# A change to a kernel

A Trainium2 kernel in Tile. Each change is traced through the code before it is run; then its result is given, and at the end why.

## The inputs

From the reference program:

~~~python
D_MODEL = 1024
BATCH = 1
SEQ = 512
DEPTH = 2
N_A = DEPTH // 2
N_B = DEPTH - N_A
EPS = 1e-6
D_FF = ((8 * D_MODEL + 3 * 256 - 1) // (3 * 256)) * 256
SSM_EXPAND = 2
D_INNER = SSM_EXPAND * D_MODEL
SSM_HEADDIM = 64
SSM_HEADS = D_INNER // SSM_HEADDIM
SSM_STATE = 128
SSM_GROUPS = 4
SSM_HPG = SSM_HEADS // SSM_GROUPS
CONV_W = 4
SSD_CHUNK = 256
D_XBC = D_INNER + 2 * SSM_GROUPS * SSM_STATE
D_SSM_IN = D_INNER + D_XBC + SSM_HEADS
NSA_HEADS = 16
NSA_KV_HEADS = 4
NSA_GROUP = NSA_HEADS // NSA_KV_HEADS
NSA_HEAD_DIM = 64
CMP_BLOCK = 32
CMP_STRIDE = 16
CMP_HIDDEN = 256
SEL_BLOCK = 64
N_SEL = 16
WINDOW = 512
Q_BLOCK = 128
N_BRANCH = 3
D_NSA_Q = NSA_HEADS * NSA_HEAD_DIM + NSA_HEADS * N_BRANCH
D_KV = 6 * NSA_KV_HEADS * NSA_HEAD_DIM
ROPE_THETA = 500000.0
ROT_DIMS = NSA_HEAD_DIM // 4
kernel_name = "yoco_mamba2_nsa_hybrid"
~~~

The reference program's inputs, by name, type and shape:

~~~text
x: float32 [1, 512, 1024]
c: float32 [1, 1024]
mod_w: float32 [2, 1024, 6144]
mod_b: float32 [2, 6144]
norm_pre_mix: float32 [2, 1024]
norm_post_mix: float32 [2, 1024]
norm_pre_ffn: float32 [2, 1024]
norm_post_ffn: float32 [2, 1024]
ffn_w_in: float32 [2, 1024, 5632]
ffn_w_out: float32 [2, 2816, 1024]
ssm_w_in: float32 [1, 1024, 5152]
ssm_conv_w: float32 [1, 4, 3072]
ssm_conv_b: float32 [1, 3072]
ssm_dt_bias: float32 [1, 32]
ssm_a_log: float32 [1, 32]
ssm_d: float32 [1, 32]
ssm_norm: float32 [1, 2048]
ssm_w_out: float32 [1, 2048, 1024]
kv_norm: float32 [1024]
kv_mod_w: float32 [1024, 2048]
kv_mod_b: float32 [2048]
w_kv: float32 [1024, 1536]
cmp_pos_k: float32 [32, 64]
cmp_w1_k: float32 [2048, 256]
cmp_w2_k: float32 [256, 64]
cmp_pos_v: float32 [32, 64]
cmp_w1_v: float32 [2048, 256]
cmp_w2_v: float32 [256, 64]
nsa_w_q: float32 [1, 1024, 1072]
nsa_w_o: float32 [1, 1024, 1024]
~~~

## The kernel

This version passes the check below. Parts that the changes do not touch are left out, as marked.

~~~python
from contextlib import ExitStack
import numpy as np
import concourse.bass as bass
import concourse.tile as tile
from concourse import mybir
from concourse._compat import with_exitstack
F32 = mybir.dt.float32
F32R = mybir.dt.float32r
BF16 = mybir.dt.bfloat16
I32 = mybir.dt.int32
AF = mybir.ActivationFunctionType
OP = mybir.AluOpType
AX = mybir.AxisListType
P = 128
S = 512
D = 1024
DFF = 2816
KD = D // P
KF = DFF // P
DI = 2048
KI = DI // P
EPS = 1e-6
NEG = -1.0e30
N_ACC = 2
MODS_SSM = (0, 0, 0, 4, 8)
MODS_FFN = (3, 4)
MODS_BEHIND = (40, 41, 42)
PLAIN = 5
FULL = [slice(0, S)]
HALVES = [slice(0, S // 2), slice(S // 2, S)]
def run(steps):
    for _ in steps:
        pass
class Weights:
    def __init__(self, kern, dram, start=0):
        self.kern, self.dram = kern, dram
        self.unit, self.skip, self.left = start // 8, start % 8, 0
        self.queue = []
    def prefetch(self):
        self.queue.append(self.kern.split_unit(self.dram[self.unit]))
        self.unit += 1
    def next(self, count=1):
        if self.left == 0:
            if not self.queue:
                self.prefetch()
            self.hi, self.lo = self.queue.pop(0)
            self.left, self.skip = 8 - self.skip, 0
        i = 8 - self.left
        self.left -= count
        assert self.left >= 0
        return (self.hi[:, i * P:(i + count) * P], self.lo[:, i * P:(i + count) * P])
    def held(self):
        assert self.left == 0
        hi, lo = self.kern.split_unit(self.dram[self.unit], held=True)
        self.unit += 1
        return [(hi[:, i * P:(i + 1) * P], lo[:, i * P:(i + 1) * P]) for i in range(8)]
class Late:
    def __init__(self, kern):
        self.kern, self.flat, self.made = kern, [], {}
    def add(self, x):
        self.flat.append(x)
    def __len__(self):
        return len(self.flat)
    def __getitem__(self, k):
        if k not in self.made:
            m = self.kern.big(dt=F32R)
            self.kern.split(m[:, 0], m[:, 1], self.flat[k])
            self.made[k] = (m[:, 0], m[:, 1])
        return self.made[k]
class Kernel:
    def __init__(self, ctx, tc, a):
        self.tc, self.nc, self.a = tc, tc.nc, a
        pool = lambda name, bufs=1, **kw: ctx.enter_context(tc.tile_pool(name=name, bufs=bufs, **kw))
        self.const = pool("const")
        self.rawp = pool("rawp", 4)
        self.wp = pool("wp", 6)
        self.t2 = pool("t2", 8)
        self.b4 = pool("b4", 33)
        self.small = pool("small", 2)
        self.psum = pool("psum", 3, space=bass.MemoryType.PSUM)
        self.dram = pool("dram", 1, space=bass.MemoryType.DRAM)
    def acc(self):
        return self.psum.tile([P, 512], F32, name="acc", bufs=N_ACC)
    def seg(self):
        return self.psum.tile([P, 512], F32, name="seg", bufs=6 - N_ACC)
    def banks(self, n, i=0):
        if n == 2:
            return [self.acc(), self.acc()] if i == 0 else [self.seg(), self.seg()]
        return [self.acc() for _ in range(min(n, N_ACC))] + [self.seg() for _ in range(n - N_ACC)]
    def mi(self):
        return self.psum.tile([P, 512], F32, name="mi", bufs=2)
    def tmp(self, shape=(P, 512), dt=F32):
        return self.t2.tile(list(shape), dt, name="t2")
    def big(self, shape=(P, 2, 512), dt=F32):
        return self.b4.tile(list(shape), dt, name="b4")
    def split(self, hi, lo, src, bias=None):
        nc = self.nc
        if bias is None:
            nc.scalar.activation(hi, src, AF.Copy)
            nc.vector.tensor_tensor(out=lo, in0=src, in1=hi.bitcast(F32), op=OP.subtract)
        else:
            nc.scalar.activation(hi, src, AF.Identity, bias=bias)
            nc.vector.scalar_tensor_tensor(out=lo, in0=src, scalar=bias, in1=hi.bitcast(F32),
                                           op0=OP.add, op1=OP.subtract)
    def split_unit(self, dram, held=False):
        nc = self.nc
        raw = self.rawp.tile([P, 1024], F32, name="raw")
        nc.sync.dma_start(raw, dram)
        if held:
            hi, lo = self.big((P, 1024), F32R), self.big((P, 1024), F32R)
        else:
            hi, lo = (self.wp.tile([P, 1024], F32R, name="w") for _ in range(2))
        self.split(hi, lo, raw)
        return hi, lo
    def mm3(self, ps, wh, wl, xh, xl, start, stop, more=False):
        nc = self.nc
        nc.tensor.matmul(ps, wh, xh, start=start, stop=False, skip_group_check=more)
        nc.tensor.matmul(ps, wh, xl, start=False, stop=False, skip_group_check=more)
        nc.tensor.matmul(ps, wl, xh, start=False, stop=stop, skip_group_check=more)
    def linear(self, weights, x, ps=None):
        ps = self.acc() if ps is None else ps
        for k, (xh, xl) in enumerate(x):
            wh, wl = weights.next()
            self.mm3(ps, wh, wl, xh, xl, k == 0, k == len(x) - 1)
        return ps
    def product(self, ps, x, w, start):
        for k in range(4):
            ks = slice(k * P, (k + 1) * P)
            self.mm3(ps, w[:, 0, ks], w[:, 1, ks], x[k][0], x[k][1], start and k == 0, k == 3, more=True)
    def factors(self, h, x, ks):
        nc = self.nc
        part = lambda k0, sl: [(h[k][0][:, sl], h[k][1][:, sl]) for k in range(k0 + ks, k0 + ks + 2)]
        for name, k0, sl in (("a11", 0, HALVES[0]), ("a12", 4, HALVES[0]), ("a22", 4, HALVES[1])):
            x.setdefault(name, []).extend(part(k0, sl))
        u = {}
        for name, k0, sl in (("11", 0, HALVES[0]), ("21", 0, HALVES[1]), ("22", 4, HALVES[1]), ("12", 4, HALVES[0])):
            u[name] = self.tmp((P, 2, 256))
            for k, (hi, lo) in enumerate(part(k0, sl)):
                nc.vector.tensor_tensor(out=u[name][:, k], in0=hi.bitcast(F32), in1=lo.bitcast(F32), op=OP.add)
        s1, s2, s3 = (self.tmp((P, 2, 256)) for _ in range(3))
        nc.vector.tensor_tensor(out=s1, in0=u["21"], in1=u["22"], op=OP.add)
        nc.vector.tensor_tensor(out=s2, in0=s1, in1=u["11"], op=OP.subtract)
        nc.vector.tensor_tensor(out=s3, in0=u["11"], in1=u["21"], op=OP.subtract)
        nc.gpsimd.tensor_tensor(out=u["12"], in0=u["12"], in1=s2, op=OP.subtract)
        def done(name, s):
            t = self.big((P, 2, 2, 256), F32R)
            self.split(t[:, 0], t[:, 1], s)
            x.setdefault(name, []).extend((t[:, 0, k], t[:, 1, k]) for k in range(2))
        done("s2", s2)
        done("s3", s3)
        done("s1", s1)
        yield
        done("s4", u["12"])
    def rights(self, dram, i):
        nc = self.nc
        xr, yr = (self.rawp.tile([P, 1024], F32, name="raw") for _ in range(2))
        nc.sync.dma_start(xr, dram[i])
        nc.sync.dma_start(yr, dram[i + 1])
        b11, b12, b21, b22 = xr[:, 0:512], xr[:, 512:1024], yr[:, 0:512], yr[:, 512:1024]
        t1, t2, t3, t4 = (self.st.tile([P, 512], F32, name="st") for _ in range(4))
        nc.gpsimd.tensor_tensor(out=t1, in0=b12, in1=b11, op=OP.subtract)
        nc.gpsimd.tensor_tensor(out=t2, in0=b22, in1=t1, op=OP.subtract)
        nc.gpsimd.tensor_tensor(out=t3, in0=b22, in1=b12, op=OP.subtract)
        nc.gpsimd.tensor_tensor(out=t4, in0=b21, in1=t2, op=OP.subtract)
        out = {}
        for name, src in (("b11", b11), ("b21", b21), ("t2", t2), ("t3", t3), ("t1", t1), ("b22", b22), ("t4", t4)):
            out[name] = (lambda src=src: self.split_half(src))
        return out
    def seven(self, dram, units, x, done, first):
        nc = self.nc
        late = None
        for i in list(units) + [None]:
            if i is not None:
                w = first if i == units[0] else self.rights(dram, i)
                one, two = self.acc(), self.seg()
                pa, pb = self.tmp(), self.tmp((P, 256))
                b1, b2, b3 = one[:, 0:256], two[:, 0:256], two[:, 256:512]
                self.product(b1, x["a11"], w["b11"](), True)
                nc.scalar.activation(pa[:, 0:256], b1, AF.Copy)
                self.product(b3, x["a12"], w["b21"](), True)
                nc.vector.tensor_tensor(out=pa[:, 0:256], in0=pa[:, 0:256], in1=b3, op=OP.add)
            if late is not None:
                j, lw, l1, l2, la, lb = late
                self.product(l1, x["s4"], lw["b22"](), False)
                self.product(l2, x["a22"], lw["t4"](), False)
                nc.vector.tensor_tensor(out=la[:, 256:512], in0=la[:, 256:512], in1=l2, op=OP.add)
                done(j, la, lb, l1)
                late = None
            if i is not None:
                self.product(b1, x["s2"], w["t2"](), False)
                nc.scalar.activation(pa[:, 256:512], b1, AF.Copy)
                self.product(b2, x["s3"], w["t3"](), True)
                self.product(b1, x["s1"], w["t1"](), False)
                nc.scalar.activation(pb, b1, AF.Copy)
                nc.vector.tensor_tensor(out=pb, in0=pb, in1=b2, op=OP.add)
                late = (i, w, b1, b2, pa, pb)
    def split_half(self, src):
        w = self.wp.tile([P, 2, 512], F32R, name="w")
        self.split(w[:, 0], w[:, 1], src)
        return w
    def linear_start(self, weights, x, count, parts):
        pss = self.banks(count)
        ws = [weights.held() for _ in range(count)]
        for sl in parts:
            for ps, w in zip(pss, ws):
                for k, (xh, xl) in enumerate(x):
                    self.mm3(ps[:, sl], w[k][0], w[k][1], xh[:, sl], xl[:, sl], k == 0, k == len(x) - 1)
        return pss
    def mod(self, n, behind=False):
        nc = self.nc
        raw = self.rawp.tile([P, 1024], F32, name="raw")
        nc.sync.dma_start(raw, self.a["mod"][n])
        i = nc.vector.scalar_tensor_tensor(out=raw, in0=raw, scalar=1.0, in1=self.cs, op0=OP.mult, op1=OP.mult,
                                           accum_out=self.modc[:, n:n + 1])
        if behind:
            self.tc.keep_in_program_order(i)
        nc.vector.tensor_tensor(out=self.modc[:, n:n + 1], in0=self.modc[:, n:n + 1],
                                in1=self.col("mod_b", n), op=OP.add)
    def mod_cols(self, first):
        return self.modc[:, first:first + KD]
    def col(self, name, i=0, n=1):
        o = VEC[name][0] + i
        return self.vec[:, o:o + n]
    def scale_cols(self, gain, mod0, plus):
        o = self.const.tile([P, KD], F32, name=f"sc_{gain[0]}_{gain[1]}")
        self.nc.vector.scalar_tensor_tensor(out=o, in0=self.mod_cols(mod0), scalar=float(plus),
                                            in1=self.col(gain[0], gain[1], KD), op0=OP.add, op1=OP.mult)
        return o
    def rsqrt(self, sums, n):
        nc = self.nc
        w = sums.shape[-1]
        v = self.small.tile([P, 4], F32, name="v")[:, 0:w]
        nc.vector.tensor_scalar(v, sums, -0.5 / n, -0.5 * EPS, op0=OP.mult, op1=OP.add)
        y0 = self.small.tile([P, 4], I32, name="y0")[:, 0:w]
        nc.vector.tensor_scalar(y0, v.bitcast(I32), -0.5, 519526879.0, op0=OP.mult, op1=OP.add)
        y = y0.bitcast(F32)
        t = self.small.tile([P, 4], F32, name="t")[:, 0:w]
        for i in range(3):
# ... lines 239 to 244 left out
            y2 = self.small.tile([P, 4], F32, name="y2")[:, 0:w]
# ... lines 246 to 248 left out
    def rstd(self, sums, n):
        nc = self.nc
        ps = self.mi()
        for t in range(4):
            nc.tensor.matmul(ps[:, t:t + 1], sums[:, t * P:(t + 1) * P], self.ones[:, 0:1], start=True, stop=True)
        y = self.rsqrt(ps[:, 0:4], n)
        ps = self.mi()
        for t in range(4):
            nc.tensor.transpose(ps[:, t * P:(t + 1) * P], y[:, t:t + 1].to_broadcast([P, P]), self.ident)
        return ps
    def unit_rows(self, x, out):
        nc = self.nc
        n = len(x)
        s = self.small.tile([P, 4], F32, name="sx", bufs=4)[:, 0:n]
# ... lines 263 to 274 left out
    def turned(self, xn, k, count=1):
        ps = self.mi()
        n = len(xn)
        for j in range(count):
            for t in range(n):
                at = (j * n + t) * P
                self.nc.tensor.transpose(ps[:, at:at + P], xn[t][:, (k + j) * P:(k + j + 1) * P], self.ident)
        return [ps[:, j * n * P:(j + 1) * n * P] for j in range(count)]
    def modulate(self, h, src, scale, shift, k, sl):
        nc = self.nc
        u = self.tmp((P, sl.stop - sl.start))
        if k % 2:
            nc.vector.tensor_scalar(u, src, scale[:, k:k + 1], shift[:, k:k + 1], op0=OP.mult, op1=OP.add)
        else:
            nc.scalar.activation(u, src, AF.Identity, scale=scale[:, k:k + 1], bias=shift[:, k:k + 1])
        self.split(h[k][0][:, sl], h[k][1][:, sl], u)
    def rows(self, cols):
        nc = self.nc
        o = self.big((P, D))
        for i in range(2):
            ps = self.mi()
            for j in range(4):
                nc.tensor.transpose(ps[:, j * P:(j + 1) * P], cols[:, 4 * i + j:4 * i + j + 1].to_broadcast([P, P]),
                                    self.ident)
            nc.scalar.activation(o[:, i * 512:(i + 1) * 512], ps, AF.Copy)
        return o
    def pairs(self, n):
        out = []
        for _ in range(n):
            t = self.big(dt=F32R)
            out.append((t[:, 0], t[:, 1]))
        return out
    def mm3_rows(self, ps, x, t, wh, wl, start, stop):
        nc = self.nc
        ts = slice(t * P, (t + 1) * P)
        nc.tensor.matmul(ps, x[0][:, ts], wh, start=start, stop=False)
        nc.tensor.matmul(ps, x[0][:, ts], wl, start=False, stop=False)
        nc.tensor.matmul(ps, x[1][:, ts], wh, start=False, stop=stop)
    def project_out(self, dram, x, x_src, gain, x_dst, first=None, after=None, mods=(), held=()):
        nc = self.nc
        nk = len(x)
        row = self.rows(gain)
        sq = self.small.tile([P, 2, 4], F32, name="sq")
        yg = [None] * 4
        def evacuate(ps, t, c):
            junk = self.tmp()
            nc.scalar.activation(junk, ps, AF.Square, accum_out=sq[:, c, t:t + 1])
            if yg[t] is None:
                yg[t] = self.big((P, D))
            cs = slice(512 * c, 512 * c + 512)
            nc.vector.tensor_tensor(out=yg[t][:, cs], in0=ps, in1=row[:, cs], op=OP.mult)
        cols = [0, 1]
        if first is not None:
            cols = [1]
            weights = Weights(self, dram)
            pss = first
            for k in range(nk):
                wh, wl = weights.next(4)
                for t in range(4):
                    self.mm3_rows(pss[t], x[k], t, wh, wl, k == 0, k == nk - 1)
                if k < len(mods):
                    self.mod(mods[k])
            for t in range(4):
                evacuate(pss[t], t, 0)
        xin = self.load_x(x_src)
        held = list(held)
        for i in range(2):
            if first is not None:
                weights = Weights(self, dram, 4 * nk)
            elif i == 0:
                held += [self.split_unit(dram[k], held=True) for k in range(len(held), nk)]
            ts = [2 * i, 2 * i + 1]
            pss = self.banks(2, i) if first is not None else self.banks(4, i)
            apart = nk if held else 6
            kept = []
            for k in range(nk):
                for ci, c in enumerate(cols):
                    if held:
                        wh, wl = (w[:, 512 * c:512 * c + 512] for w in held[k])
                    else:
                        wh, wl = weights.next(4)
                    if k >= nk - apart:
                        kept.append((k, ci, wh, wl))
                        continue
                    for t in ts:
                        self.mm3_rows(pss[2 * ci + t - ts[0]], x[k], t, wh, wl, k == 0, k == nk - 1)
            for t in ts:
                for k, ci, wh, wl in kept:
                    self.mm3_rows(pss[2 * ci + t - ts[0]], x[k], t, wh, wl, k == 0, k == nk - 1)
                for ci, c in enumerate(cols):
                    evacuate(pss[2 * ci + t - ts[0]], t, c)
            for part in ([t] for t in ts) if after is None else [ts]:
                lo, hi = part[0], part[-1] + 1
                s = self.small.tile([P, 2], F32, name="s")[:, 0:hi - lo]
                nc.vector.tensor_tensor(out=s, in0=sq[:, 0, lo:hi], in1=sq[:, 1, lo:hi], op=OP.add)
                rs = self.rsqrt(s, D)
                for t in part:
                    for cs in [slice(0, D)] if after is not None else [slice(0, 512), slice(512, D)]:
                        nc.vector.scalar_tensor_tensor(out=xin[t][:, cs], in0=yg[t][:, cs], scalar=rs[:, t - lo:t - lo + 1],
                                                       in1=xin[t][:, cs], op0=OP.mult, op1=OP.add)
                        nc.sync.dma_start(x_dst[t][:, cs], xin[t][:, cs])
            if after is not None:
                xn = [yg[t] for t in ts]
                self.unit_rows([xin[t] for t in ts], xn)
                after(xn, HALVES[i])
    def constants(self, places, name):
        t = self.big((P, sum(n for _, n in places.values())))
        self.nc.sync.dma_start(t, self.a[name])
        return lambda key: t[:, places[key][0]:places[key][0] + places[key][1]]
    def load_x(self, src):
        out = []
        for t in range(4):
            out.append(self.big((P, D)))
            self.nc.sync.dma_start(out[t], src[t])
        return out
    def x_scratch(self, name):
        return self.dram.tile([4, P, D], F32, name=name)
    def run(self, out):
        nc = self.nc
        a = self.a
        self.vec = self.const.tile([P, NVEC], F32, name="vec")
        self.modc = self.const.tile([P, 112], F32, name="modc")
        self.ident = self.const.tile([P, P], F32, name="ident")
        self.identb = self.const.tile([P, P], BF16, name="identb")
        self.ones = self.const.tile([P, P], F32, name="ones")
        crow = self.rawp.tile([P, D], F32, name="raw")[0:1]
        self.cs = self.big((P, D))
        nc.sync.dma_start(crow, a["c"])
        x = self.load_x(a["x"])
        nc.scalar.dma_start(self.ident, a["ident"])
        nc.scalar.dma_start(self.vec, a["vec"])
        nc.gpsimd.memset(self.ones, 1.0)
        nc.vector.tensor_copy(out=self.identb, in_=self.ident)
        for i in range(2):
            ps = self.mi()
            nc.tensor.matmul(ps, self.ones[0:1, :], crow[:, i * 512:(i + 1) * 512], start=True, stop=True)
            nc.scalar.activation(self.cs[:, i * 512:(i + 1) * 512], ps, AF.Silu)
        xa, xb, xc = (self.x_scratch(n) for n in ("xa", "xb", "xc"))
        h = self.mamba(x, a["x"], xa)
        h = self.ffn(0, h, xa, xb)
        h = self.nsa(h, xb, xc)
        self.ffn(1, h, xc, out)
    def before(self, gain, mod0, keep=None):
        h, scales = [], []
        def after(xn, sl):
            if not h:
                h.extend(self.pairs(KD))
                scales.append(self.scale_cols(gain, mod0 + 8, 1.0))
            scale = scales[0]
            for k in range(0, KD, 2):
                src = self.turned(xn, k, 2)
                for j in range(2):
                    self.modulate(h, src[j], scale, self.mod_cols(mod0), k + j, sl)
                    if keep is not None:
                        self.nc.scalar.activation(keep[k + j][:, sl], src[j], AF.Copy)
        return h, after
    def ffn(self, i, h, x_src, x_dst):
        nc = self.nc
        win = Weights(self, self.a[f"ffn_in{i}"])
        mods = [] if i else list(range(40, 112))
        start, each = MODS_FFN
        mid = []
        pss = self.linear_start(win, h, 6, HALVES)
        if i:
            return self.ffn_seven(win, h, pss, x_src, x_dst)
        for f in range(KF):
            pa, pb = pss[2 * f:2 * f + 2] if f < 3 else (self.linear(win, h), self.linear(win, h))
            s = self.tmp()
            nc.scalar.activation(s, pa, AF.Silu)
            nc.vector.tensor_tensor(out=s, in0=s, in1=pb, op=OP.mult)
            m = self.big(dt=F32R)
            self.split(m[:, 0], m[:, 1], s)
            mid.append((m[:, 0], m[:, 1]))
            if f >= start:
                for j in mods[(f - start) * each:(f - start + 1) * each]:
                    self.mod(j, j in MODS_BEHIND)
        gain = self.scale_cols(("post_ffn", 8 * i), 48 * i + 40, 0.0)
        first = [self.seg() for _ in range(4)]
        keep = [self.big() for _ in range(KD // 2)]
        keep = [keep[k // 2][:, k % 2] for k in range(KD)]
        h, after = self.before(("kv_norm", 0), 96, keep)
        self.project_out(self.a["ffn_out0"], mid, x_src, gain, x_dst, first, after)
        return h, keep
    def ffn_seven(self, win, h, pss, x_src, x_dst):
        nc = self.nc
        mid = Late(self)
        flat = []
        def tile(f):
            if f % 2 == 0:
                flat.append(self.big())
            return flat[f // 2][:, f % 2]
        def start(f, pa, pb):
            s = self.tmp()
            nc.scalar.activation(s, pa, AF.Silu)
            m = tile(f)
            nc.vector.tensor_tensor(out=m, in0=s, in1=pb, op=OP.mult)
            mid.add(m)
        es = ExitStack()
        self.st = es.enter_context(self.tc.tile_pool(name="seven", bufs=5))
        x, dram, units = {}, self.a["ffn_in1"], range(2 * PLAIN, 2 * KF, 2)
        engines = mybir.EngineType
        with self.tc.manual_schedule(engines={engines.Activation, engines.DVE, engines.Pool}):
            a = self.factors(h, x, 0)
            next(a)
            win.prefetch()
            start(0, *pss[0:2])
            win.prefetch()
            b = self.factors(h, x, 2)
            next(b)
            start(1, *pss[2:4])
            win.prefetch()
            start(2, *pss[4:6])
            run(a)
            win.prefetch()
            run(b)
            pss = [self.linear(win, h) for _ in range(2)]
            first = self.rights(dram, units[0])
            start(3, *pss)
            pss = [self.linear(win, h) for _ in range(2)]
            for name in ("b11", "b21"):
                w = first[name]()
                first[name] = lambda w=w: w
            start(4, *pss)
        def done(i, a, b, b1):
            nc.scalar.activation(a, a, AF.Silu)
            m = tile(i // 2)
            nc.vector.tensor_tensor(out=m[:, 0:256], in0=a[:, 0:256], in1=b1, op=OP.mult)
            nc.vector.tensor_tensor(out=m[:, 256:512], in0=a[:, 256:512], in1=b, op=OP.mult)
            mid.add(m)
        with es:
            self.seven(dram, units, x, done, first)
        gain = self.scale_cols(("post_ffn", 8), 48 + 40, 0.0)
        return self.project_out(self.a["ffn_out1"], mid, x_src, gain, x_dst, [self.seg() for _ in range(4)])
    def conv(self, ps, j):
        nc = self.nc
        t = self.tmp()
        nc.scalar.activation(t, ps, AF.Identity, scale=self.col("conv_w", 3 * 24 + j), bias=self.col("conv_b", j))
        for i in (1, 2, 3):
            nc.vector.scalar_tensor_tensor(out=t[:, i:S], in0=ps[:, 0:S - i], scalar=self.col("conv_w", (3 - i) * 24 + j),
                                           in1=t[:, i:S], op0=OP.mult, op1=OP.add)
        return t
    def steps(self, ps, c):
        nc = self.nc
        t = self.tmp((32, 512))
        nc.scalar.activation(t, ps[0:32, :], AF.Identity, bias=self.col("dt_bias")[0:32])
        yield
# ... lines 521 to 537 left out
        dt = self.keep.tile([P, 4, 32], F32, name="dt")
        nc.vector.scalar_tensor_tensor(out=dt.rearrange("p b h -> p (b h)"), in0=p, scalar=2.0, in1=m,
                                       op0=OP.mult, op1=OP.add)
        al = self.keep.tile([P, 32], F32, name="al")
        src = self.a["a_log"]
        nc.sync.dma_start(al, bass.AP(tensor=src.tensor, offset=src.offset, ap=[[0, P], [1, 32]]))
        nc.scalar.activation(al, al, AF.Exp)
        da = self.tmp((P, 4, 32))
        for b in range(4):
            nc.vector.scalar_tensor_tensor(out=da[:, b], in0=dt[:, b], scalar=-1.0, in1=al, op0=OP.mult, op1=OP.mult)
        ps = self.mi()
        tri = c("tri")
# ... lines 550 to 559 left out
        self.nacs = self.keep.tile([P, 4, 32], F32, name="nacs")
        nc.vector.tensor_scalar(self.nacs, acs, -1.0, None, op0=OP.mult)
        self.tdt = self.keep.tile([P, 2, 32], F32, name="tdt")
# ... lines 563 to 569 left out
        at = self.tmp((32, 512))
        nc.scalar.activation(at, pt[0:32, :], AF.Copy)
        self.acsd = self.dram.tile([32, S], F32, name="acsd")
        nc.sync.dma_start(self.acsd, at)
        self.dt = dt
    def mamba(self, x, x_src, x_dst):
        nc = self.nc
        with ExitStack() as es:
            self.keep = es.enter_context(self.tc.tile_pool(name="ssm", bufs=1))
# ... lines 579 to 583 left out
            scale = self.const.tile([P, KD], F32, name="sc_first")
# ... lines 585 to 595 left out
            def split_group(g):
                for u in yn[g]:
                    m = self.big(dt=F32R)
                    self.split(m[:, 0], m[:, 1], u)
                    xo.append((m[:, 0], m[:, 1]))
# ... lines 601 to 640 left out
    def gate(self, w, h, out, ps=None):
        ps = self.linear(w, h, ps)
        self.nc.scalar.activation(out, ps, AF.Silu)
        return out
    def exponents(self, hd, c):
        nc = self.nc
        e = self.big((P, 768))
        nc.sync.dma_start(e[:, 0:512], self.acsd[hd:hd + 1, :].to_broadcast([P, 512]))
        v = e[:, 0:512].rearrange("p (k b l) -> p k b l", k=2, b=2)
        mask = c("mask_t")[:, None, :].to_broadcast([P, 2, P])
        nc.gpsimd.tensor_tensor(out=e[:, 512:768].rearrange("p (k l) -> p k l", k=2), in0=v[:, :, 1], in1=mask,
                                op=OP.add)
        nc.gpsimd.tensor_tensor(out=v[:, :, 0], in0=v[:, :, 0], in1=mask, op=OP.add)
        return e
    def ssd(self, g, bt, ct, xs, w, h, c, zs):
# ... lines 656 to 693 left out
        st = self.tmp()
        nc.scalar.activation(st, ps, AF.Copy)
        ssq = self.small.tile([P, 512], F32, name="ssq")
# ... lines 697 to 738 left out
    def rope(self, ps, factor, flat, out):
        nc = self.nc
        nc.scalar.activation(flat, ps, AF.Copy, scale=factor)
        yield
        sw = self.tmp()
        nc.vector.stream_shuffle(out=sw, in_=flat, mask=ROT_SWAP)
        nc.gpsimd.tensor_tensor(out=sw, in0=sw, in1=self.sin, op=OP.mult)
        r = self.tmp()
        nc.vector.tensor_tensor(out=r, in0=flat, in1=self.cos, op=OP.mult)
        yield
        nc.vector.tensor_tensor(out=r, in0=r, in1=sw, op=OP.add)
        hl = self.big(dt=F32R)
        nc.scalar.activation(hl[:, 0], r, AF.Copy)
        yield
        nc.vector.tensor_tensor(out=hl[:, 1], in0=r, in1=hl[:, 0].bitcast(F32), op=OP.subtract)
        out(hl)
    def compress_in(self, ps, t, t2):
        nc = self.nc
        d = self.tmp((P, 2, 256))
        nc.scalar.activation(d, ps.rearrange("p (i two) -> p two i", two=2), AF.Copy)
        for i in range(2):
            for par in range(2):
                nc.sync.dma_start(t2[64 * par:64 * par + 64, 2 * t + i], d[64 * i:64 * i + 64, par])
    def compress_blocks(self, t2, which):
        nc = self.nc
        pe = self.col("pe_" + which, 0, 16)
        win = t2.rearrange("p h (c r) -> p r h c", r=8)
        out = []
        for g in range(2):
            hi = self.big((P, 8, 4, 32), F32R)
            lo = self.big((P, 8, 4, 32), F32R)
            nc.gpsimd.memset(hi[:, :, 1:4, 31:32].bitcast(F32), 0.0)
            nc.gpsimd.memset(lo[:, :, 1:4, 31:32].bitcast(F32), 0.0)
            self.split(hi[:, :, :, 0:31], lo[:, :, :, 0:31], win[:, :, :, g:g + 31])
            self.split(hi[:, :, 0, 31], lo[:, :, 0, 31], pe[:, 8 * g:8 * g + 8])
            out += [(hi[:, r].rearrange("p h c -> p (h c)"), lo[:, r].rearrange("p h c -> p (h c)")) for r in range(8)]
        return out
    def compress(self, blocks, which, c):
# ... lines 777 to 779 left out
        for r, (hi, lo) in enumerate(blocks):
            wh, wl = weights.next(2)
            self.mm3(ps[:, 0:256], hi, lo, wh, wl, r == 0, r == 15)
        hid = self.tmp((P, 256))
        nc.vector.tensor_copy(out=hid, in_=ps[:, 0:256])
        ps = self.mi()
        for b in range(2):
            nc.tensor.matmul(ps[:, b * P:(b + 1) * P], hid[:, b * P:(b + 1) * P], c("add_pe"), start=True, stop=True)
        ht = self.tmp((P, 2, P))
        nc.scalar.activation(ht.rearrange("p a b -> p (a b)"), ps[:, 0:256], AF.Silu)
        return ht
    def nsa(self, came, x_src, x_dst):
        nc = self.nc
        hk, xt = came
        with ExitStack() as es:
            keep = self.keep = es.enter_context(self.tc.tile_pool(name="att", bufs=1))
            c = self.constants(CST_A, "cst_a")
            self.mask_q = keep.tile([P, P], BF16, name="mask_q")
            nc.vector.tensor_copy(out=self.mask_q, in_=c("mask_q"))
            rot = self.big()
            self.cos, self.sin = rot[:, 0], rot[:, 1]
            nc.sync.dma_start(self.cos, self.a["cos"])
            nc.sync.dma_start(self.sin, self.a["sin"])
            w2 = keep.tile([P, 2, 192], F32, name="w2")
            nc.sync.dma_start(w2, self.a["cmp2"])
            kc = keep.tile([P, 4, 64], F32, name="kc")
            nc.gpsimd.memset(kc, 0.0)
            w = Weights(self, self.a["kv"])
            pss = self.linear_start(w, hk, 6, HALVES)
            tile = lambda: pss.pop(0) if pss else self.linear(w, hk)
            t2 = {}
            for which in "kv":
                t2[which] = self.big((P, 4, 256))
                for t in range(2):
                    self.compress_in(tile(), t, t2[which])
            ks = [[self.big(dt=F32R) for _ in range(2)] for _ in range(4)]
            for br in range(2):
                for t in range(2):
                    def spread(hl, br=br, t=t):
                        for i in range(2):
                            for part in range(2):
                                for half in range(2):
                                    nc.sync.dma_start(ks[2 * t + i][part][64 * half:64 * half + 64, br].bitcast(F32),
                                                      hl[64 * i:64 * i + 64, part].bitcast(F32))
                    run(self.rope(tile(), 1.0, self.tmp(), spread))
            blocks = {which: self.compress_blocks(t2[which], which) for which in "kv"}
            pv = self.banks(4)
            for k in range(KD):
                wh, wl = w.next(4)
                for b in range(4):
                    bs = slice(b * P, (b + 1) * P)
                    self.mm3(pv[b], hk[k][0][:, bs], hk[k][1][:, bs], wh, wl, k == 0, k == KD - 1)
            vt = []
            for b in range(4):
                if b % 2 == 0:
                    v2 = self.big()
                nc.scalar.activation(v2[:, b % 2], pv[b], AF.Copy)
                vt.append(v2[:, b % 2])
            scale = self.scale_cols(("pre_mix", 8), 48 + 8, 1.0)
            h = self.pairs(KD)
            for k in range(KD):
                self.modulate(h, xt[k], scale, self.mod_cols(48), k, FULL[0])
            w = Weights(self, self.a["q"])
            ps = self.linear(w, h)
            gt = self.tmp((64, 512))
            nc.scalar.activation(gt, ps[0:64], AF.Copy)
            ps = self.mi()
            for b in range(4):
                nc.tensor.transpose(ps[:, b * 64:(b + 1) * 64], gt[:, b * P:(b + 1) * P], self.ident[0:64, 0:64])
            gates = keep.tile([P, 4, 64], F32, name="gates")
# ... lines 850 to 854 left out
            def queries(t):
                if t % 2 == 0:
                    flats[t // 2] = self.big()
                ps = self.acc()
                for k, (xh, xl) in enumerate(h):
                    wh, wl = w.next()
                    self.mm3(ps, wh, wl, xh, xl, k == 0, k == KD - 1)
                    yield
                yield from self.rope(ps, 0.125, flats[t // 2][:, t % 2], lambda hl: qs.update({t: hl}))
# ... lines 864 to 875 left out
            vc = self.big((P, 4, 2, P))
            nc.gpsimd.memset(vc, 0.0)
            rep = self.big((P, 2, 4, 4, 32))
            for b in range(2):
# ... lines 880 to 894 left out
            def av(t, b):
                if b == order[0]:
                    pos[t] = self.acc()
                self.weigh(pos[t], p.pop((t, b)), vt, t, b, b == order[0])
                if b == order[-1]:
                    nc.tensor.matmul(pos[t], vc[:, t // 2, t % 2], pcs[t // 2], start=False, stop=True,
                                     skip_group_check=True)
                    m = self.big(dt=F32R)
                    self.split(m[:, 0], m[:, 1], pos.pop(t))
                    o.append((m[:, 0], m[:, 1]))
# ... lines 905 to 944 left out
    def compressed(self, flat, kc, gates, kv, c, o):
        nc = self.nc
        add = c("cmp_add").rearrange("p (b c) -> p b c", c=32)
# ... lines 948 to 958 left out
        m = self.small.tile([P, 16], F32, name="cm")
# ... lines 960 to 965 left out
        d = self.small.tile([P, 4, 4], F32, name="cd")
# ... lines 967 to 977 left out
    def scores(self, q, ks, t, b):
# ... lines 979 to 982 left out
        nm = self.small.tile([P, 4], F32, name="nm", bufs=4)
        d = self.small.tile([P, 4], F32, name="d", bufs=4)
# ... lines 985 to 1012 left out
        return {"p": p, "d": d}
    def normalise(self, unit, gates, t, b):
        nc = self.nc
        d = unit["d"]
        nc.vector.reciprocal(d, d)
        g = gates[:, b, 6 * t:6 * t + 6].rearrange("p (i r) -> p i r", r=3)[:, :, 1:3]
        nc.vector.tensor_tensor(out=d.rearrange("p (i r) -> p i r", r=2), in0=d.rearrange("p (i r) -> p i r", r=2),
                                in1=g, op=OP.mult)
        for i, p in enumerate(unit["p"]):
            nc.vector.tensor_scalar(p, p, d[:, i:i + 1], None, op0=OP.mult)
    def turn_over(self, unit, b, part):
        nc = self.nc
        n = (b + 1) * P
# ... lines 1026 to 1047 left out
        return out
    def weigh(self, po, unit, vt, t, b, first):
        bs = slice(b * P, (b + 1) * P)
        kv = t // 2
        for r in range(2):
            for a in range(b + 1):
                for i in range(2):
                    self.nc.tensor.matmul(po[64 * i:64 * i + 64, bs],
                                          vt[a][:, r * 256 + kv * 64:r * 256 + kv * 64 + 64],
                                          unit["w"][2 * i + r][:, a * P:(a + 1) * P],
                                          start=first and r == 0 and a == 0, stop=True,
                                          skip_group_check=True)
@with_exitstack
def trunk(ctx, tc, a, out):
    Kernel(ctx, tc, a).run(out)
ROT_SWAP = list(range(8, 16)) + list(range(0, 8)) + list(range(16, 32))
def _places(items):
    at, o = {}, 0
    for name, n in items:
        at[name] = (o, n)
        o += n
    return at, o
VEC, NVEC = _places([("mod_b", 112), ("pre_mix", 16), ("post_mix", 16), ("pre_ffn", 16), ("post_ffn", 16),
                     ("kv_norm", 8), ("conv_w", 96), ("conv_b", 24), ("ssm_norm", 16), ("ssm_d", 16),
                     ("dt_bias", 1), ("pe_k", 16), ("pe_v", 16)])
CST_M, _ = _places([("tri", 128), ("mask_t", 128)])
CST_A, _ = _places([("mask_q", 128), ("add_pe", 128), ("cmp_add", 128), ("cmp_ok", 128)])
# ... lines 1075 to 1089 left out
    return np.eye(P, dtype=np.float32), m, q, np.concatenate([cos, cos]), np.concatenate([sin, sin])
def _cols(v):
    return np.ascontiguousarray(v).reshape(-1, P).T
def _blocks(w, order):
    k, n = w.shape
    b = w.reshape(k // P, P, n // P, P).transpose(0, 2, 1, 3)
    i = np.array(order)
    b = b[i[:, 0], i[:, 1]]
    return np.ascontiguousarray(b.reshape(-1, 8, P, P).transpose(0, 2, 1, 3)).reshape(-1, P, 8 * P)
def _plain(w, tiles=None):
    k, n = w.shape[0] // P, w.shape[1] // P
    return _blocks(w, [(i, j) for j in (range(n) if tiles is None else tiles) for i in range(k)])
def _halves(w):
    return _blocks(w, [(k, n) for c in range(2) for k in range(w.shape[0] // P) for n in range(4 * c, 4 * c + 4)])
def _rows(w, width):
    k, n = w.shape
    per = 1024 // n
    return np.ascontiguousarray(w.reshape(k // P // per, per, P, n).transpose(0, 2, 1, 3)).reshape(-1, P, 1024)
def prepare(i):
    g = {k: np.asarray(v) for k, v in i.items()}
    r = {"c": g["c"], "a_log": g["ssm_a_log"].reshape(1, 32)}
    r["x"] = g["x"][0].reshape(4, P, D)
    r["mod"] = np.concatenate([g["mod_w"][0].T, g["mod_w"][1].T, g["kv_mod_w"].T]).reshape(112, P, D)
    vec = [_cols(g["mod_b"].reshape(-1)), _cols(g["kv_mod_b"])]
    for n in ("norm_pre_mix", "norm_post_mix", "norm_pre_ffn", "norm_post_ffn", "kv_norm"):
        vec.append(_cols(g[n].reshape(-1)))
    vec += [_cols(g["ssm_conv_w"][0].reshape(-1)), _cols(g["ssm_conv_b"][0]), _cols(g["ssm_norm"][0])]
    vec += [_cols(np.repeat(g["ssm_d"][0], 64)), np.tile(g["ssm_dt_bias"][0], 4)[:, None]]
    for n in "kv":
        vec.append(g["cmp_pos_" + n].reshape(16, P).T)
    r["vec"] = np.ascontiguousarray(np.concatenate(vec, 1))
    r["ident"], r["cst_m"], r["cst_a"], r["cos"], r["sin"] = _constants()
    w = g["ssm_w_in"][0]
    z, xbc, dt = w[:, :DI], w[:, DI:DI + 3072], w[:, DI + 3072:]
    w = np.concatenate([np.tile(dt, (1, 4)), z, xbc], 1)
    tiles = [0]
    for q in range(4):
        tiles += [17 + 16 + q, 17 + 20 + q] + [17 + 4 * q + j for j in range(4)] + [1 + 4 * q + j for j in range(4)]
    r["ssm_in"] = _blocks(w, [(k, n) for k in range(KD) for n in tiles[:6]]
                          + [(k, n) for n in tiles[6:] for k in range(KD)])
    r["ssm_out"] = _halves(g["ssm_w_out"][0])
    for j in range(2):
        n = PLAIN if j else KF
        order = [(k, t) for f in range(n) for t in (f, KF + f) for k in range(KD)]
        order += [(k, t) for f in range(n, KF) for h in range(2) for t in (f, KF + f) for k in range(4 * h, 4 * h + 4)]
        r[f"ffn_in{j}"] = _blocks(g["ffn_w_in"][j], order)
        r[f"ffn_out{j}"] = _halves(g["ffn_w_out"][j])
    w = g["w_kv"]
    k = _plain(w, [0, 1, 2, 3, 4, 5, 8, 9])
    v = _rows(np.concatenate([w[:, 768:1024], w[:, 1280:1536]], 1), 512)
    r["kv"] = np.concatenate([k, v])
    w = g["nsa_w_q"][0]
    gate = w[:, D:]
    r["q"] = _plain(np.concatenate([gate, gate, gate[:, :32], w[:, :D]], 1))
    r["o"] = _blocks(g["nsa_w_o"][0], [(k, n) for k in range(KD) for n in range(KD)])
    for n in "kv":
        r["cmp1_" + n] = _rows(g["cmp_w1_" + n], 256)
# ... lines 1147 to 1149 left out
def kernel(**inputs):
    import concourse.bacc as bacc
    from concourse.bass_utils import run_bass_kernel_spmd
    arrays = {f"in_{k}_dram": v for k, v in prepare(inputs).items()}
    nc = bacc.Bacc("TRN2", target_bir_lowering=False, num_devices=1)
    a = {k[3:-5]: nc.dram_tensor(k, v.shape, F32, kind="ExternalInput").ap() for k, v in arrays.items()}
    out = nc.dram_tensor("out_0_dram", (4, P, D), F32, kind="ExternalOutput").ap()
    with tile.TileContext(nc) as tc:
        trunk(tc, a, out)
    r = run_bass_kernel_spmd(nc, [arrays], core_ids=[0])
    return np.asarray(r.results[0]["out_0_dram"]).reshape(1, S, D)
~~~

## The check

Each version is built for the chip and then run in the instruction-level simulator with its race detector on. The run must end, and the outputs must be finite and agree with the reference within bounds. A version can fail by a data race, a semaphore race, a deadlock, NaN or inf, wrong values, a read of memory that it has not written, or a refusal by the build. The simulator fills memory that was never written with NaN and refuses most reads of bytes that still belong to an earlier tile. Tile gives a tile its slot at its first write; tiles of one tag take their slots in the order in which the code first writes them, while other ready work may be reordered; a deadlock over slots is found when the kernel is built.

## Change 1, to the kernel above

~~~diff
--- before.py
+++ after.py
@@ -23,8 +23,9 @@
 NEG = -1.0e30
 N_ACC = 2
 MODS_SSM = (0, 0, 0, 4, 8)
-MODS_FFN = (3, 4)
-MODS_BEHIND = (40, 41, 42)
+MODS_IN = (*range(40, 48), *range(96, 112), 48, 49)
+MODS_OUT = tuple(range(50, 83))
+MODS_KV = tuple(range(83, 96))
 PLAIN = 5
 FULL = [slice(0, S)]
 HALVES = [slice(0, S // 2), slice(S // 2, S)]
@@ -138,10 +139,10 @@
             for k, (hi, lo) in enumerate(part(k0, sl)):
                 nc.vector.tensor_tensor(out=u[name][:, k], in0=hi.bitcast(F32), in1=lo.bitcast(F32), op=OP.add)
         s1, s2, s3 = (self.tmp((P, 2, 256)) for _ in range(3))
-        nc.vector.tensor_tensor(out=s1, in0=u["21"], in1=u["22"], op=OP.add)
-        nc.vector.tensor_tensor(out=s2, in0=s1, in1=u["11"], op=OP.subtract)
+        nc.vector.tensor_tensor(out=s1, in0=u["22"], in1=u["21"], op=OP.subtract)
+        nc.vector.scalar_tensor_tensor(out=s2, in0=s1, scalar=-1.0, in1=u["11"], op0=OP.mult, op1=OP.subtract)
         nc.vector.tensor_tensor(out=s3, in0=u["11"], in1=u["21"], op=OP.subtract)
-        nc.gpsimd.tensor_tensor(out=u["12"], in0=u["12"], in1=s2, op=OP.subtract)
+        nc.vector.scalar_tensor_tensor(out=u["12"], in0=u["12"], scalar=-1.0, in1=s2, op0=OP.mult, op1=OP.subtract)
         def done(name, s):
             t = self.big((P, 2, 2, 256), F32R)
             self.split(t[:, 0], t[:, 1], s)
@@ -154,14 +155,15 @@
     def rights(self, dram, i):
         nc = self.nc
         xr, yr = (self.rawp.tile([P, 1024], F32, name="raw") for _ in range(2))
+        t2, t3, t4 = (self.st.tile([P, 512], F32, name="st") for _ in range(3))
         nc.sync.dma_start(xr, dram[i])
         nc.sync.dma_start(yr, dram[i + 1])
-        b11, b12, b21, b22 = xr[:, 0:512], xr[:, 512:1024], yr[:, 0:512], yr[:, 512:1024]
-        t1, t2, t3, t4 = (self.st.tile([P, 512], F32, name="st") for _ in range(4))
-        nc.gpsimd.tensor_tensor(out=t1, in0=b12, in1=b11, op=OP.subtract)
-        nc.gpsimd.tensor_tensor(out=t2, in0=b22, in1=t1, op=OP.subtract)
-        nc.gpsimd.tensor_tensor(out=t3, in0=b22, in1=b12, op=OP.subtract)
-        nc.gpsimd.tensor_tensor(out=t4, in0=b21, in1=t2, op=OP.subtract)
+        nc.sync.dma_start(t3, dram[i][:, 512:1024])
+        nc.gpsimd.dma_start(xr[:, 512:1024], dram[i][:, 0:512], accum_op=OP.add)
+        nc.gpsimd.dma_start(t3, dram[i + 1][:, 512:1024], accum_op=OP.add)
+        b11, t1, b21, b22 = xr[:, 0:512], xr[:, 512:1024], yr[:, 0:512], yr[:, 512:1024]
+        nc.gpsimd.tensor_tensor(out=t2, in0=b22, in1=t1, op=OP.add)
+        nc.gpsimd.tensor_tensor(out=t4, in0=b21, in1=t2, op=OP.add)
         out = {}
         for name, src in (("b11", b11), ("b21", b21), ("t2", t2), ("t3", t3), ("t1", t1), ("b22", b22), ("t4", t4)):
             out[name] = (lambda src=src: self.split_half(src))
@@ -206,14 +208,12 @@
                 for k, (xh, xl) in enumerate(x):
                     self.mm3(ps[:, sl], w[k][0], w[k][1], xh[:, sl], xl[:, sl], k == 0, k == len(x) - 1)
         return pss
-    def mod(self, n, behind=False):
+    def mod(self, n):
         nc = self.nc
         raw = self.rawp.tile([P, 1024], F32, name="raw")
         nc.sync.dma_start(raw, self.a["mod"][n])
-        i = nc.vector.scalar_tensor_tensor(out=raw, in0=raw, scalar=1.0, in1=self.cs, op0=OP.mult, op1=OP.mult,
-                                           accum_out=self.modc[:, n:n + 1])
-        if behind:
-            self.tc.keep_in_program_order(i)
+        nc.vector.scalar_tensor_tensor(out=raw, in0=raw, scalar=1.0, in1=self.cs, op0=OP.mult, op1=OP.mult,
+                                       accum_out=self.modc[:, n:n + 1])
         nc.vector.tensor_tensor(out=self.modc[:, n:n + 1], in0=self.modc[:, n:n + 1],
                                 in1=self.col("mod_b", n), op=OP.add)
     def mod_cols(self, first):
@@ -334,6 +334,7 @@
                     self.mm3_rows(pss[t], x[k], t, wh, wl, k == 0, k == nk - 1)
                 if k < len(mods):
                     self.mod(mods[k])
+            mods = mods[nk:]
             for t in range(4):
                 evacuate(pss[t], t, 0)
         xin = self.load_x(x_src)
@@ -358,6 +359,9 @@
                         continue
                     for t in ts:
                         self.mm3_rows(pss[2 * ci + t - ts[0]], x[k], t, wh, wl, k == 0, k == nk - 1)
+                if mods and i and k % 2 == 0:
+                    self.mod(mods[0])
+                    mods = mods[1:]
             for t in ts:
                 for k, ci, wh, wl in kept:
                     self.mm3_rows(pss[2 * ci + t - ts[0]], x[k], t, wh, wl, k == 0, k == nk - 1)
@@ -431,32 +435,7 @@
     def ffn(self, i, h, x_src, x_dst):
         nc = self.nc
         win = Weights(self, self.a[f"ffn_in{i}"])
-        mods = [] if i else list(range(40, 112))
-        start, each = MODS_FFN
-        mid = []
         pss = self.linear_start(win, h, 6, HALVES)
-        if i:
-            return self.ffn_seven(win, h, pss, x_src, x_dst)
-        for f in range(KF):
-            pa, pb = pss[2 * f:2 * f + 2] if f < 3 else (self.linear(win, h), self.linear(win, h))
-            s = self.tmp()
-            nc.scalar.activation(s, pa, AF.Silu)
-            nc.vector.tensor_tensor(out=s, in0=s, in1=pb, op=OP.mult)
-            m = self.big(dt=F32R)
-            self.split(m[:, 0], m[:, 1], s)
-            mid.append((m[:, 0], m[:, 1]))
-            if f >= start:
-                for j in mods[(f - start) * each:(f - start + 1) * each]:
-                    self.mod(j, j in MODS_BEHIND)
-        gain = self.scale_cols(("post_ffn", 8 * i), 48 * i + 40, 0.0)
-        first = [self.seg() for _ in range(4)]
-        keep = [self.big() for _ in range(KD // 2)]
-        keep = [keep[k // 2][:, k % 2] for k in range(KD)]
-        h, after = self.before(("kv_norm", 0), 96, keep)
-        self.project_out(self.a["ffn_out0"], mid, x_src, gain, x_dst, first, after)
-        return h, keep
-    def ffn_seven(self, win, h, pss, x_src, x_dst):
-        nc = self.nc
         mid = Late(self)
         flat = []
         def tile(f):
@@ -471,7 +450,8 @@
             mid.add(m)
         es = ExitStack()
         self.st = es.enter_context(self.tc.tile_pool(name="seven", bufs=5))
-        x, dram, units = {}, self.a["ffn_in1"], range(2 * PLAIN, 2 * KF, 2)
+        x, dram, units = {}, self.a[f"ffn_in{i}"], range(2 * PLAIN, 2 * KF, 2)
+        mods = [] if i else list(MODS_IN)
         engines = mybir.EngineType
         with self.tc.manual_schedule(engines={engines.Activation, engines.DVE, engines.Pool}):
             a = self.factors(h, x, 0)
@@ -495,16 +475,27 @@
                 w = first[name]()
                 first[name] = lambda w=w: w
             start(4, *pss)
-        def done(i, a, b, b1):
+        def done(unit, a, b, b1):
             nc.scalar.activation(a, a, AF.Silu)
-            m = tile(i // 2)
-            nc.vector.tensor_tensor(out=m[:, 0:256], in0=a[:, 0:256], in1=b1, op=OP.mult)
-            nc.vector.tensor_tensor(out=m[:, 256:512], in0=a[:, 256:512], in1=b, op=OP.mult)
+            m = tile(unit // 2)
+            for part, v in ((m[:, 0:256], b1), (m[:, 256:512], b)):
+                at = a[:, 0:256] if v is b1 else a[:, 256:512]
+                nc.vector.scalar_tensor_tensor(out=part, in0=at, scalar=-1.0, in1=v, op0=OP.mult, op1=OP.mult)
             mid.add(m)
+            for _ in range(1 + unit // 2 % 2):
+                if mods:
+                    self.mod(mods.pop(0))
         with es:
             self.seven(dram, units, x, done, first)
-        gain = self.scale_cols(("post_ffn", 8), 48 + 40, 0.0)
-        return self.project_out(self.a["ffn_out1"], mid, x_src, gain, x_dst, [self.seg() for _ in range(4)])
+        gain = self.scale_cols(("post_ffn", 8 * i), 48 * i + 40, 0.0)
+        first = [self.seg() for _ in range(4)]
+        if i:
+            return self.project_out(self.a["ffn_out1"], mid, x_src, gain, x_dst, first)
+        keep = [self.big() for _ in range(KD // 2)]
+        keep = [keep[k // 2][:, k % 2] for k in range(KD)]
+        h, after = self.before(("kv_norm", 0), 96, keep)
+        self.project_out(self.a["ffn_out0"], mid, x_src, gain, x_dst, first, after, MODS_OUT)
+        return h, keep
     def conv(self, ps, j):
         nc = self.nc
         t = self.tmp()
@@ -804,6 +795,7 @@
             nc.sync.dma_start(w2, self.a["cmp2"])
             kc = keep.tile([P, 4, 64], F32, name="kc")
             nc.gpsimd.memset(kc, 0.0)
+            mods = list(MODS_KV)
             w = Weights(self, self.a["kv"])
             pss = self.linear_start(w, hk, 6, HALVES)
             tile = lambda: pss.pop(0) if pss else self.linear(w, hk)
@@ -822,6 +814,7 @@
                                     nc.sync.dma_start(ks[2 * t + i][part][64 * half:64 * half + 64, br].bitcast(F32),
                                                       hl[64 * i:64 * i + 64, part].bitcast(F32))
                     run(self.rope(tile(), 1.0, self.tmp(), spread))
+                    self.mod(mods.pop(0))
             blocks = {which: self.compress_blocks(t2[which], which) for which in "kv"}
             pv = self.banks(4)
             for k in range(KD):
@@ -829,6 +822,8 @@
                 for b in range(4):
                     bs = slice(b * P, (b + 1) * P)
                     self.mm3(pv[b], hk[k][0][:, bs], hk[k][1][:, bs], wh, wl, k == 0, k == KD - 1)
+                for _ in range(1 if k else 2):
+                    self.mod(mods.pop(0))
             vt = []
             for b in range(4):
                 if b % 2 == 0:
@@ -1129,7 +1124,7 @@
                           + [(k, n) for n in tiles[6:] for k in range(KD)])
     r["ssm_out"] = _halves(g["ssm_w_out"][0])
     for j in range(2):
-        n = PLAIN if j else KF
+        n = PLAIN
         order = [(k, t) for f in range(n) for t in (f, KF + f) for k in range(KD)]
         order += [(k, t) for f in range(n, KF) for h in range(2) for t in (f, KF + f) for k in range(4 * h, 4 * h + 4)]
         r[f"ffn_in{j}"] = _blocks(g["ffn_w_in"][j], order)
~~~

### Trace

1. Hunks in order.
- Constants: `MODS_IN`, `MODS_OUT`, `MODS_KV` replace `MODS_FFN`, `MODS_BEHIND`.
- `factors`: signs of s1, s2, s4; s4 moves from Pool to DVE (tag t2).
- `rights`: three `st` tiles instead of four; two accumulating DMAs on the gpsimd queue into xr[:, 512:1024] and t3.
- `mod`: ordering argument removed.
- `project_out`: leftover `mods` run in pass i=1 (tag raw, modc).
- `ffn`: both layers take the seven-product path; `done` multiplies by -1 and runs mods.
- `nsa`: 13 mods in the kv part, so `self.cs` (tag b4) lives longer.
- `prepare`: `n = PLAIN` for both layers.

2. Does the sign algebra hold? Old form: S1=a21+a22, S2=S1-a11, S3=a11-a21, S4=a12-S2; T1=b12-b11, T2=b22-T1, T3=b22-b12, T4=b21-T2. Negate a12, a22, b12 and b21. The true product keeps column 1 and negates column 2. Then S1=a21-a22, which is minus the new s1, and T1=-(b11+b12), which is minus the new t1, so s1·t1 agrees. The new s2=-s1-a11=S2 and t2=b22+t1=T2. S3 is unchanged and t3=b22+b12. The new s4=-a12-s2=S4, against b22. The P4 term is (-a22)·(-(b21+t2))=a22·t4, and P2 is a12·b21. All seven agree.

3. Are the negated outputs the ones corrected? `l1` and `pb` hold C12 and C22, both negated; `la` holds C11 and C21, both positive. Silu is applied to `a`, and `scalar=-1.0` multiplies by `b1` and `b`. The selection `v is b1` takes a[:, 0:256] with b1 and a[:, 256:512] with b. Signs close. Each such instruction has one PSUM input.

4. Do the accumulating DMAs produce the right operands? xr[:, 512:1024] receives b12 by the full xr load, then adds `dram[i][:, 0:512]`, giving b11+b12. t3 receives b12, then adds `dram[i + 1][:, 512:1024]`, giving b12+b22. Both are F32 to F32 on gpsimd; the Trainium skill's DMA page allows accumulate only on SWDGE. That page also warns that an accumulate beside another access to the same bytes can lose data, and that queue order gives no order. Here each accumulate touches a tile already written by a sync DMA, so Tile records the overlap and places the completion wait. `b11` reads bytes 0..2047 of xr, disjoint from the accumulated half. Pool's t2 read of t1 and ACT's t3 read follow through the same tile tracking. Each row is 512 elements, one run, and no destination is repeated.

5. Can the `st` tag lock? Three tiles per unit, first written in the order t3, t2, t4. At the next unit's writes only the old t4 must remain: 1+3=4 of 5 slots. Room remains on a first, middle (f=12) and last (f=21) trip.

6. Can the raw tag lock now that xr lives until the t1 split and yr until the late b22 split? Writes run xr(i+1), yr(i+1), then mods from `done(i)`. By then all reads of xr(i) and yr(i) precede in code. Two pending new tiles plus at most two mod tiles make 4 of 4. A mod tile needs only its DMA, cs and DVE, so it frees itself; xr(i+2) follows.

7. Count the mods. Units are 10,12,..,42: f=5..21, 17 trips. Odd f run 2 (9×2=18), even f run 1 (8), 26 in total. `MODS_IN` holds 8+16+2=26. `MODS_OUT` holds 33: 22 in the first pass, then `mods[nk:]` leaves 11, and k=0,2,..,20 is 11 trips. `MODS_KV` holds 13: 4 after ropes, then 2+7. Together they cover 40..111 exactly.

8. Is each written before its reader is coded? post_ffn needs 40..47: first in `MODS_IN`. kv_norm needs 96..111: also there. The nsa modulation needs 48..63: 48,49 in `MODS_IN`, 50..63 in the first pass of `MODS_OUT`. The post-mix and ffn1 columns from 64 to 95 are written before the end of the kv loop, ahead of their consumers. No stale column is read.

9. Does cs overfill b4 (33)? At the start of ffn0: h 8, held 12, cs 1, factors 8, flat 3 makes 32 even with no release. Seven: 8+8+11+1=28. Output projection: mid 22, row 1, yg 4, xin 4, cs 1 makes 32.

10. `after` for half 0 then wants h 8 and keep 4, total 44. Does that lock? Their writers wait, while the i=1 matmuls are ready. The junk tile of i=1 is behind the `modulate` tiles in tag t2, so evacuation is blocked. But with `first`, t=2 and t=3 have separate seg banks, so both finish all matmuls without evacuation and release the 22 mid tiles. The new i=1 mods take only raw slots. The wait resolves.

11. nsa with cs: hk 8, xt 4, c 1, rot 1, cs 1, t2 2, ks 8 is 25. The k blocks make 29, t2[k] leaves 28; the v blocks make 32, then 31. Two v2 tiles give 33 at most, after pv has released hk. The held 12 fall away once their matmuls finish: 15+12+2=29 before ks, and ks waits on matmuls already ready. cs frees after the last mod, which needs no b4 slot.

12. Space: the seven pool is 5×2 KiB and opens in ffn0 after the ssm pool closes, with the same standing pools as in ffn1, where it already fits. t2 in `factors` is 7, then 1+7=8 of 8, unchanged; s4 in place on DVE is emitted before its split.

13. Weight layout: 6 held units and 4 prefetches consume 10 = 2·PLAIN, and `range(2 * PLAIN, 2 * KF, 2)` begins there for both layers. `n = PLAIN` matches.

14. The lines of `mamba`, `ssd` and others are left out, so their use of `mods` or removed names is not settled here. The removed ordering on mods 40..42 concerned scheduling only; data waits come from Tile.

15. Weighing: no fault found. The riskiest new access is the accumulate into xr[:, 512:1024] straight after the sync load; it is closed by the tracked overlap on the tile written by `nc.sync.dma_start(xr, dram[i])`. The tightest place is b4 in ffn0 and nsa, 32 to 33 of 33, closed by matmuls that need no new b4 tile. The forecast is a pass, with residual risk in slot order.

Verdict before the run: it passes the check (chance of passing: 80 in 100).

### Result

The version passed the check.

## Why change 1 passed

A near version read memory that it had not written, or went out of bounds:

~~~text
RuntimeError: Attempt to read data for sbuf tensor modc_79 (id: 7) accessed memory that's partially uninitialized
~~~

From that version to this one:

~~~diff
--- before.py
+++ after.py
@@ -24,7 +24,7 @@
 N_ACC = 2
 MODS_SSM = (0, 0, 0, 4, 8)
-MODS_IN = (*range(40, 48), *range(96, 112), 48)
-MODS_OUT = tuple(range(49, 82))
-MODS_KV = tuple(range(82, 96))
+MODS_IN = (*range(40, 48), *range(96, 112), 48, 49)
+MODS_OUT = tuple(range(50, 83))
+MODS_KV = tuple(range(83, 96))
 PLAIN = 5
 FULL = [slice(0, S)]
@@ -823,5 +823,5 @@
                     bs = slice(b * P, (b + 1) * P)
                     self.mm3(pv[b], hk[k][0][:, bs], hk[k][1][:, bs], wh, wl, k == 0, k == KD - 1)
-                if mods:
+                for _ in range(1 if k else 2):
                     self.mod(mods.pop(0))
             vt = []
~~~

The easiest place to break is the hand-counted share of the modulation columns. The `nsa` part calls `self.mod(mods.pop(0))` once after each of four ropes, then eight times over `k` plus one extra from `for _ in range(1 if k else 2)`. That is 4+2+7 = 13, the length of `MODS_KV = tuple(range(83, 96))`.

The near version had `tuple(range(82, 96))`, 14 columns, and `if mods:`, one call per `k`, so 4+8 = 12. Columns 94 and 95 stayed in the list and were never written. `scale_cols(("post_ffn", 8 * i), 48 * i + 40, 0.0)` with i=1 reads columns 88 to 95. The message names `modc_79` as partially uninitialized. It does not name the reading instruction, so that reader is likely, being the one printed read that covers both columns.

The rule comes from the message and the check: most reads of bytes never written are refused, this one of `modc` among them. The counts come from the code. Column 49 moved into `MODS_IN`, where 17 trips of `done` offer 26 calls for 26 entries. `MODS_OUT` keeps 33, used as 22+11.

The accumulating DMAs are the other new risk. The DMA page asks for a completion wait before an accumulate; Tile derives it from the overlap on `xr` and `t3`. The run shows no race.

On a chip. No chip run of this version is shown, and a pass in the simulator leaves that open.

The trace in hindsight. The forecast was right. Step 7 decided it: 26, 33 and 13 recount exactly against the call sites, and this is the count that the near version missed. Step 8 ties those columns to their readers.

Step 11 is false in "33 at most, after pv has released hk": 31 plus two `v2` tiles is 33 only while the eight `hk` tiles are still held; after their release it is 25. Its 25 before the blocks also leaves out `hl` in `rope`, which takes a b4 slot for each rope while its copies run.

Step 3 is false in "Each such instruction has one PSUM input": only the product with `b1` reads PSUM, since `b` is `pb`, a t2 tile in SBUF. The conclusion stands, as neither instruction has two PSUM inputs.

Step 14 rested on left-out lines. The result settles its doubt about removed names, the slot questions of steps 5, 6, 10 and 11, and the signs of steps 2 and 3 within the check's bounds.

To carry over. When column writes are shared out over several loops by hand-made lists, count the calls at each site against each list's length, since entries left over in a list raise no error until a later read of the unwritten columns, and a guard such as `if mods:` also hides surplus calls.
